# A change to a kernel

A Trainium2 kernel in raw Bass. Each change is traced through the code before it is run; then its result is given, and at the end why.

## The inputs

From the reference program:

~~~python
D_MODEL = 1024
BATCH = 1
SEQ = 512
DEPTH = 2
DEC_BATCH = 8
DEC_SEQ = 8
PAST_LEN = 512
PAGE_SIZE = 128
N_MIXERS = 2
N_NSA_LAYERS = (DEPTH + 1) // 2
N_GDN_LAYERS = DEPTH // 2
NSA_HEAD_DIM = 64
NSA_HEADS = D_MODEL // NSA_HEAD_DIM
NSA_KV_GROUPS = 4
NSA_Q_WIDTH = NSA_HEADS * NSA_HEAD_DIM
NSA_KV_WIDTH = NSA_KV_GROUPS * NSA_HEAD_DIM
NSA_N_KV = 6
NSA_CACHED = 4
NSA_IN = NSA_Q_WIDTH + NSA_N_KV * NSA_KV_WIDTH + 3 * NSA_HEADS
CMP_BLOCK = 32
CMP_STRIDE = 16
SEL_BLOCK = 64
SEL_TOP_N = 8
WINDOW = 512
NSA_Q_BLOCK = 64
FORCE_BONUS = 1e4
REL_BUCKETS = 32
REL_MAX_DIST = 128
GDN_HEAD_K = 128
GDN_HEAD_V = 128
GDN_QK_HEADS = D_MODEL // GDN_HEAD_K
GDN_V_HEADS = 2 * GDN_QK_HEADS
GDN_QK_W = GDN_QK_HEADS * GDN_HEAD_K
GDN_V_W = GDN_V_HEADS * GDN_HEAD_V
GDN_CONV = 4
GDN_CONV_CH = 2 * GDN_QK_W + GDN_V_W
GDN_IN = GDN_CONV_CH + GDN_V_W + 2 * GDN_V_HEADS
GDN_CHUNK = 64
FFN_HIDDEN = 4 * D_MODEL
RMS_EPS = 1e-6
NEG_INF = -1e30
~~~

The reference program's inputs, by name, type and shape:

~~~text
x_prompt: float32 [1, 512, 1024]
x_sample: float32 [8, 8, 1024]
cache_kv: float32 [1, 40, 128, 4, 4, 64]
cache_win: float32 [1, 8, 512, 2, 4, 64]
state_ssm: float32 [1, 8, 16, 128, 128]
state_conv: float32 [1, 8, 3, 4096]
page_table: int32 [8, 4]
rel_bias: float32 [32, 16]
norm_mix: float32 [2, 1024]
norm_ffn: float32 [2, 1024]
norm_final: float32 [1024]
nsa_w_in: float32 [1, 1024, 2608]
nsa_w_out: float32 [1, 1024, 1024]
nsa_cmp_w1: float32 [1, 2, 32, 64, 64]
nsa_cmp_w2: float32 [1, 2, 64, 64]
nsa_cmp_pe: float32 [1, 2, 32, 64]
gdn_w_in: float32 [1, 1024, 6176]
gdn_conv_w: float32 [1, 4, 4096]
gdn_a_log: float32 [1, 16]
gdn_dt_bias: float32 [1, 16]
gdn_norm_w: float32 [1, 128]
gdn_w_out: float32 [1, 2048, 1024]
ffn_w1: float32 [2, 1024, 4096]
ffn_w2: float32 [2, 4096, 1024]
~~~

## The kernel

This version passes the check below. Parts that the changes do not touch are left out, as marked.

~~~python
from contextlib import ExitStack
import numpy as np
import concourse.bass as bass
from concourse import mybir
F32 = mybir.dt.float32
I32 = mybir.dt.int32
ALU = mybir.AluOpType
ACT = mybir.ActivationFunctionType
AX = mybir.AxisListType.X
D = 1024
KD = D // 128
TP = 512
NSEQ, TD = 8, 8
TS = NSEQ * TD
# ... lines 15 to 33 left out
def constants():
    i = np.arange(128)[:, None]
    j = np.arange(128)[None, :]
    c = {}
    c["ident"] = (i == j)
    c["incl"] = (i <= j)
    c["after"] = (i > j)
    same = (i // 8 == j // 8)
    c["incl_seq"] = c["incl"] & same
    c["after_seq"] = c["after"] & same
    out = {k: v.astype(np.float32) for k, v in c.items()}
    i, j = i % 64, j[:, 0:64]
    for b in (2, 4, 8, 16, 32):
        m = (i // (2 * b) == j // (2 * b)) & ((i // b) % 2 == 1) & ((j // b) % 2 == 0)
        out[f"merge{b}"] = -m.astype(np.float32)
    out["pair_c"] = -((i // 2 == j // 2) & (i % 2 == 0) & (j % 2 == 1)).astype(np.float32)
    out["ident_c"] = (i == j).astype(np.float32)
    q = np.arange(128)[:, None, None] + 128 * np.arange(PT)[None, :, None]
    e = CST * np.arange(NC)[None, None, :] + CB - 1
    out["cmp_mask"] = (q >= e).astype(np.float32).reshape(128, PT * NC)
    r = np.arange(128)
    out["group_sum"] = ((r[:, None] // 32 == r[None, :] // 32) & (r[:, None] % 8 == r[None, :] % 8)).astype(np.float32)
    out["win_mask"] = np.where(np.arange(8)[None, :] <= (r % 8)[:, None], NEG, 0).astype(np.float32)
    out["blk_no"] = np.broadcast_to(np.arange(1, 9, dtype=np.float32), (128, 8))
    out["seq_of"] = ((r[:, None] // 8) == np.arange(8)[None, :]).astype(np.float32)
    out["seq_in_half"] = (r[:, None] // 8 % 4 == np.arange(4)[None, :]).astype(np.float32)
    c0, s0 = np.arange(128) * CST, np.arange(9) * 64
    ov = np.minimum(c0[:, None] + CB, s0[None] + 64) - np.maximum(c0[:, None], s0[None])
    out["overlap"] = np.maximum(ov, 0).astype(np.float32) / CB
    dist = DMAX - np.arange(LREV)
    n = np.maximum(dist, 0)
    large = 16 + (np.log(np.maximum(n, 1).astype(np.float32) / 16) / np.float32(np.log(8.0)) * 16).astype(np.int32)
    bucket = np.where(n < 16, n, np.minimum(large, 31))
    oh = np.zeros((128, LREV), np.float32)
# ... lines 68 to 84 left out
def release_semaphores(S, keep=()):
# ... lines 86 to 89 left out
    S.held = kept
# ... lines 91 to 106 left out
        self.S, self.kslots = S, kslots
# ... lines 108 to 113 left out
def dense_prefetch(sp, S, nxt, prev=None):
# ... lines 115 to 144 left out
def dense_products(pe, S, d, moving, scaled=None, between=None):
# ... lines 146 to 148 left out
    def group(it, g):
        for ks in range(d.kslots):
# ... lines 151 to 153 left out
            if isinstance(it, int):
                pe.wait_ge(d.loaded[slot], 16 * (it * uses + v // SLOTS + 1))
            else:
                pe.wait_ge(d.loaded[slot], it * (16 * uses) + 16 * (v // SLOTS + 1))
            for m in range(2):
                pair = 2 * (g % 2) + m
                if ks == 0:
                    pe.wait_ge(d.bank_free, it * (2 * gb) + 2 * g + m + 1)
# ... lines 162 to 176 left out
        for it in range(iters):
# ... lines 178 to 188 left out
def dense_chunks(eng, S, d, emit, after=None, ready=None):
# ... lines 190 to 196 left out
    def body(it, groups):
        for g in range(groups):
            for m in range(2):
                eng.wait_ge(made, it * (2 * gb) + 2 * g + m + 1 + base)
# ... lines 201 to 220 left out
def norm_scalar(act, S, n, arrived=None):
# ... lines 222 to 234 left out
def norm_vector(dve, S, n, between=None):
# ... lines 236 to 255 left out
        S.pages_in = S.sem("pages_in")
# ... lines 257 to 267 left out
def setup_bias_out(act, S, u):
    act.wait_ge(u.line_sb, 2)
    near, rows = S.near_dram[0:1, :], S.rows_dram[0:1, :]
    act.dma_start(bass.AP(near.tensor, 0, [[128 * NEAR, H], [NEAR, 128], [1, NEAR]]),
                 u.line[:, DMAX - 255:DMAX - 255 + NEAR].unsqueeze(1).broadcast_to([H, 128, NEAR])).then_inc(u.line_out, 16)
    act.dma_start(bass.AP(rows.tensor, 0, [[TD * ROW, H], [ROW + 1, TD], [1, PAST + 2 * TD - 1]]),
                 u.line[:, 0:PAST + 2 * TD - 1].unsqueeze(1).broadcast_to([H, TD, PAST + 2 * TD - 1])).then_inc(u.line_out, 16)
def setup_bias_back(sp, S, u):
    sp.wait_ge(u.line_out, 32)
    near, rows = S.near_dram[0:1, :], S.rows_dram[0:1, :]
# ... lines 278 to 313 left out
        mm = nc.tensor.matmul(S.pairs[:, 3, half, :], S.ones[:], sq[:, 0, half * HT:half * HT + HT], start=True, stop=True)
# ... lines 315 to 335 left out
def nsa_in_stage(S):
    nc = S.nc
    NS = NSEQ + 1
    STR = PAST // CST
# ... lines 340 to 354 left out
    with ExitStack() as ctx:
# ... lines 356 to 364 left out
        raw = [raw_a[:], S.x[:].rearrange("p k t -> p (k t)"), raw_b[:], raw_a[:]]
# ... lines 366 to 379 left out
        def _(sp):
# ... lines 381 to 383 left out
            sp.dma_start(S.x_dram[:], raw[1]).then_inc(x_out, 16)
# ... lines 385 to 524 left out
        def _(dve):
# ... lines 526 to 557 left out
            for u in range(4):
# ... lines 559 to 561 left out
                for g in range(2):
# ... lines 563 to 567 left out
                    if u in (0, 2):
                        at = NS * STR
# ... lines 570 to 581 left out
def prompt_attention_stage(S):
    nc = S.nc
    NJ = PT * 4
    with ExitStack() as ctx:
# ... lines 586 to 605 left out
        turned, turned_out, pv = sem("pa_turned"), sem("pa_turned_out"), sem("pa_pv")
        cmp_read, cstep, cexp, cready = sem("pa_cmp_read"), sem("pa_cstep"), sem("pa_cexp"), sem("pa_cready")
        cpv, o_done, o_out = sem("pa_cpv"), sem("pa_o_done"), sem("pa_o_out")
        S.kv_in = [sem(f"da_kv_in{b}") for b in range(KV_BUFFERS)]
# ... lines 610 to 620 left out
        slot, at = {}, 0
        for job in range(NJ):
# ... lines 623 to 629 left out
        chunk_no, at = {}, 0
# ... lines 631 to 644 left out
        def blocks_of(g):
            return [(0, i) for i in range(PT)] if g == 0 else (
                [(1, i) for i in range(1, PT)] if g == 1 else [(2, 2), (2, 3), (3, 3)])
# ... lines 648 to 660 left out
        def _(pe):
# ... lines 662 to 676 left out
            def qk(job, i):
# ... lines 678 to 694 left out
            def turn(job, g):
                for half in range(2):
# ... lines 697 to 704 left out
                    mm.then_inc(turned, 1)
            def cmp_turn(m):
                for half in range(2):
# ... lines 708 to 714 left out
                    mm.then_inc(turned, 1)
# ... lines 716 to 749 left out
        def _(act):
# ... lines 751 to 754 left out
            def exp(job, i):
                k = slot[job, i]
                for half in range(2):
                    act.wait_ge(maxed, unit(job, i, half))
                    if i == 0 and job >= 3:
                        act.wait_ge(turned, chunk_no[job - 3, half, 2] + 1)
# ... lines 761 to 766 left out
            def turned_copy(job, g):
                cols = 128 * len(blocks_of(g))
                to = pt_at(g)
                for half in range(2):
                    n = chunk_no[job, half, g]
                    act.wait_ge(turned, n + 1)
# ... lines 773 to 779 left out
            def cmp_turned(m):
                for half in range(2):
                    n = chunk_no["cmp", m, half]
                    act.wait_ge(turned, n + 1)
# ... lines 784 to 797 left out
        def _(dve):
# ... lines 799 to 841 left out
            def cmp_normal(m):
# ... lines 843 to 857 left out
                if m >= 1:
                    dve.wait_ge(turned, chunk_no["cmp", m - 1, 1] + 1)
# ... lines 860 to 909 left out
def decode_attention_stage(S):
# ... lines 911 to 914 left out
    with ExitStack() as ctx:
# ... lines 916 to 932 left out
        A, TB, TN, OB, XB = 0, 2, 4, 5, 7
        vec, q_set, newb_set, news_set = sem("da_vec"), sem("da_q_set"), sem("da_newb_set"), sem("da_news_set")
# ... lines 935 to 939 left out
        turned, turned_out, pv = sem("da_turned"), sem("da_turned_out"), sem("da_pv")
# ... lines 941 to 959 left out
        def _(pool):
# ... lines 961 to 970 left out
            def new_scores(w):
                n, br = WINDOWS[w]
                if w >= 3:
                    pool.wait_ge(turned, w - 2)
                g.tensor_copy(sc[w % 3][:, PAST:PAST + TS], news[:, n, br, :]).then_inc(tail, 1)
            def selection(n):
                if n >= 2:
                    pool.wait_ge(cached, WINDOWS.index((n - 2, 0)) + 1)
                g.tensor_tensor(rowb_sel[:, n % 2, :].rearrange("p (b t) -> p b t", t=64),
                                S.rowb[:, 0:PAST].rearrange("p (b t) -> p b t", t=64),
                                hit[:, n, :].unsqueeze(2).broadcast_to([128, NBLK, 64]), ALU.add).then_inc(sel_set, 1)
# ... lines 982 to 991 left out
        def _(pe):
# ... lines 993 to 1011 left out
            def qk(w):
# ... lines 1013 to 1021 left out
            def turn(w):
# ... lines 1023 to 1028 left out
                nc.tensor.transpose(S.ps[0:TS, TN, 0:128], sc[w % 3][:, PAST:PAST + TS], S.c("ident")).then_inc(turned, 1)
# ... lines 1030 to 1044 left out
            def turn_out(n):
# ... lines 1046 to 1048 left out
                nc.tensor.transpose(S.ps[:, XB, 0:128], o2[:].rearrange("p a d -> p (a d)"), S.c("ident")).then_inc(o_turned, 1)
# ... lines 1050 to 1083 left out
        def _(act):
# ... lines 1085 to 1096 left out
            def copies(w):
                act.wait_ge(turned, w + 1)
# ... lines 1099 to 1124 left out
        def _(dve):
# ... lines 1126 to 1131 left out
            def scores(w):
# ... lines 1133 to 1135 left out
                if w >= 3:
                    dve.wait_ge(turned, w - 2)
# ... lines 1138 to 1146 left out
            def combine(n):
                bank = S.ps[:, OB + n % 2, :]
# ... lines 1149 to 1173 left out
            for h in range(2):
                dve.wait_ge(new_mm, h + 1)
                v.tensor_tensor(news[:, 4 * h:4 * h + 4], S.ps[:, OB + h, :].rearrange("p (n b t) -> p n b t", n=4, b=2),
                                newb[:, 4 * h:4 * h + 4].unsqueeze(2).broadcast_to([128, 4, 2, TS]), ALU.add).then_inc(news_set, 1)
# ... lines 1178 to 1224 left out
        self.kind, self.part, self.index, self.units = kind, part, index, units
def mlp_blocks():
    blocks, u = [], 0
    for part in range(2):
# ... lines 1229 to 1236 left out
class Final:
    STARTS, WIDTHS = (0, 128, 256, 384, 448), (128, 128, 128, 64, 128)
    def __init__(self, S, x_sum, prod):
# ... lines 1240 to 1243 left out
        flat = S.ps[:].rearrange("p b c -> p (b c)")
        self.sum = lambda c: flat[:, 384 * c:384 * c + 1]
        self.sums = flat[:, 0:1920].rearrange("p (c t) -> p c t", c=5)[:, :, 0]
        self.rows = S.pairs[:, 1]
# ... lines 1248 to 1296 left out
        mm = total(c)
# ... lines 1298 to 1320 left out
        v.tensor_scalar(f.diag[:, c, 0:w], S.c("ident")[:, 0:w], f.columns(2)[:, c:c + 1], None, ALU.mult
                        ).then_inc(f.diagonal, 1)
# ... lines 1323 to 1339 left out
def mlp_stage(S, layer, index, nxt):
# ... lines 1341 to 1343 left out
    blocks = mlp_blocks()
# ... lines 1345 to 1350 left out
    with ExitStack() as ctx:
# ... lines 1352 to 1395 left out
        def _(pe):
            for n, blk in enumerate(blocks):
# ... lines 1398 to 1402 left out
                for p, begin, end in FIRST_DOWN_RUNS if opening else [(p, 0, pairs) for p in PRODUCTS]:
# ... lines 1404 to 1428 left out
                    for pair in range(begin, end):
                        if n == 0 and p == 1:
                            pe.wait_ge(weighted, pair + 1)
                        if blk.kind == "down" and blk.index == 0:
                            pe.wait_ge(hidden, 5 * (8 * blk.part + pair) + HIDDEN[p])
# ... lines 1434 to 1474 left out
        def _(pool):
# ... lines 1476 to 1491 left out
            for n, blk in enumerate(blocks):
# ... lines 1493 to 1505 left out
                else:
# ... lines 1507 to 1513 left out
                    g.tensor_tensor(x2, x2, u3[:, n % 2:n % 2 + 1, :].broadcast_to([128, 2, HT]), ALU.add).then_inc(x_added, 1)
# ... lines 1515 to 1517 left out
        def _(dve):
# ... lines 1519 to 1598 left out
            dve.wait_ge(c12, len(blocks))
            if final:
                final_vector(dve, S, final)
def add_seven_stage(S, name, pairs, q, nxt, room=None, back=None):
# ... lines 1603 to 1606 left out
    blocks = [range(per * i, per * i + per) for i in range(4)]
    block_of = lambda unit: unit // per
    with ExitStack() as ctx:
# ... lines 1610 to 1626 left out
        def moving(p, pair):
            at = q[:, pair // q.shape[2], pair % q.shape[2]]
# ... lines 1629 to 1647 left out
        def _(pe):
            for n, units in enumerate(blocks):
# ... lines 1650 to 1652 left out
                for p in order(n):
# ... lines 1654 to 1672 left out
                    for pair in range(pairs):
                        mm = nc.tensor.matmul(S.ps[:, base + BANK[p], 0:HT], stationary(p, units[pair // 4], pair % 4),
                                              moving(p, pair), start=pair == 0 and p in OPENS, stop=pair == pairs - 1,
                                              skip_group_check=True)
# ... lines 1677 to 1685 left out
        def _(pool):
            g = nc.gpsimd
            def sum_weights(n):
# ... lines 1689 to 1693 left out
                at = 4 * per * n
                for s in slots:
                    g.tensor_tensor(wsum[:, s, 0], quad[:, s, 2], quad[:, s, 3], ALU.add).then_inc(w_summed, 1)
                pool.wait_ge(w_summed, at + per)
# ... lines 1698 to 1701 left out
                pool.wait_ge(w_summed, at + 2 * per)
# ... lines 1703 to 1707 left out
            for n in range(4):
# ... lines 1709 to 1716 left out
                g.tensor_tensor(x2, x2, u3[:, n % 2:n % 2 + 1, :].broadcast_to([128, 2, HT]), ALU.add).then_inc(x_added, 1)
# ... lines 1718 to 1753 left out
def gdn_in_stage(S):
# ... lines 1755 to 1766 left out
    with ExitStack() as ctx:
# ... lines 1768 to 1797 left out
        gate_mm, gate_row, turned, gate, lut, cumsum_mm, zeroed = (
            sem(k) for k in ("gate_mm", "gate_row", "turned", "gate", "lut", "cumsum_mm", "zeroed"))
# ... lines 1800 to 1813 left out
        def _(sp):
# ... lines 1815 to 1817 left out
            sp.dma_start(params[:, 0, :], S.dram["gdn_a_log"].broadcast_to([128, GV])).then_inc(loaded, 16)
            sp.dma_start(params[:, 1, :], S.dram["gdn_dt_bias"].broadcast_to([128, GV])).then_inc(loaded, 16)
# ... lines 1820 to 1838 left out
        def _(pe):
            def after_block(n):
# ... lines 1841 to 1862 left out
                if n == TURN:
# ... lines 1864 to 1868 left out
                    mm.then_inc(turned, 1)
# ... lines 1870 to 1932 left out
        def _(act):
# ... lines 1934 to 1968 left out
            for n in range(NB + 4):
# ... lines 1970 to 1982 left out
                if n == SUMS + 1:
                    act.wait_ge(cumsum_mm, 1)
                    for at, dst in ((0, S.upto), (80, S.rest)):
                        a_.activation(dst[:, 0:PT, :], S.ps[:, base + 1, HT + at:HT + at + 64].rearrange("p (i h) -> p i h", h=GV),
                                      ACT.Exp).then_inc(lut, 1)
                        a_.activation(dst[0:TS, PT, :], S.ps[0:TS, base + 1, HT + at + 64:HT + at + 80], ACT.Exp).then_inc(lut, 1)
# ... lines 1989 to 2025 left out
        def _(pool):
# ... lines 2027 to 2039 left out
            def normalise(n):
                at = 2 * (n % 2)
# ... lines 2042 to 2083 left out
        def _(dve):
# ... lines 2085 to 2121 left out
            for n in range(NB + 4):
# ... lines 2123 to 2134 left out
                if n == TURN + 1:
                    dve.wait_ge(turned, 1)
# ... lines 2137 to 2182 left out
LEVELS = (2, 4, 8, 16, 32)
SEQ_LEVELS = (2, 4)
class Counted:
    def __init__(self, S, name, steps):
        self.order = {e: {step: i + 1 for i, step in enumerate(names)} for e, names in steps.items()}
        self.sem = {e: S.sem(f"{name}_{e}") for e in steps}
# ... lines 2189 to 2202 stand in the diff
def wait_step(eng, c, e, job, step=None):
    n = len(c.order[e])
    k = 0 if step is None else c.order[e][step]
    eng.wait_ge(c.sem[e], job * n + (n + k))
def compact(t, rows):
    return t[0:rows].rearrange("p j t -> p (j t)")[:, 0:256].rearrange("p (j t) -> p j t", j=4)
def flat(t, rows):
    return t[0:rows].rearrange("p j t -> p (j t)")[:, 0:4 * rows]
def head(t, j, rows):
    return flat(t, rows)[:, rows * j:rows * j + rows]
def halves(a):
    return a.rearrange("p (h t) -> p h t", h=2)
def seq_total(S, hg, j):
    return S.total_seq[:, :, bass.ds(hg * 4 + j, 1)].broadcast_to([128, NSEQ, 128])
def gdn_stage(S):
    nc = S.nc
    zd, out_d = S.dense["gdn_z"], S.dense["gdn_out"]
    with ExitStack() as ctx:
# ... lines 2221 to 2223 left out
        zs = sb("silu_z", [128, 4, T])
        small = sb("gdn_small", [128, 2, 3, 4])
        names = ("a", "t", "tt", "u", "qk", "qdec", "kb", "vb", "kdec")
        tiles = sb("gdn_tiles", [128, 2, len(names), 4, 128])
        buf = [{k: tiles[:, p, n] for n, k in enumerate(names)} for p in range(2)]
        wide = [{k: b[k].rearrange("p j t -> p (j t)") for k in names} for b in buf]
        inverse = tiles[:, :, names.index("tt")]
        turned = lambda b, rows: wide[b]["t"][0:rows, 256:512].rearrange("p (j t) -> p j t", j=4)
        raw = lambda b, rows: compact(buf[b]["kdec"], rows)
        seq_state = S.x[:].rearrange("p k t -> p (k t)")[:, 0:4 * NSEQ * 128].rearrange("p (j n v) -> p j n v", j=4, n=NSEQ)
        zm = sb("gdn_zm", [128, NSEQ, 128])
        ue = [buf[1][k][0:TS] for k in ("vb", "qk")]
        C = [Counted(S, f"gdn_tile{p}", tile_steps(LEVELS)) for p in range(2)]
        Q = Counted(S, "gdn_seq", tile_steps(SEQ_LEVELS))
        N = [Counted(S, f"gdn_norm{p}", NORM_STEPS) for p in range(2)]
        NQ = Counted(S, "gdn_norm_seq", NORM_STEPS)
        xn_ready, z_out, gated = sem("gdn_xn_ready"), sem("gdn_z_out"), sem("gdn_gated")
        upper_zero = sem("gdn_upper_zero")
        state_out, seq_in, seq_out = sem("gdn_state_out"), sem("gdn_seq_in"), sem("gdn_seq_out")
        S.seq_stored = (seq_out, 64)
# ... lines 2244 to 2247 left out
        rows_of = lambda c: TS if c is Q else 128
        blocks_of = lambda c: 1 if c is Q else 2
        levels_of = lambda c: SEQ_LEVELS if c is Q else LEVELS
        def before(b, hg, pr):
            if pr == 0:
                return (Q, hg - 1) if b == 0 else (C[1], 2 * hg - 1)
            return (C[b], 2 * hg) if pr == 1 else (C[b], 2 * hg + 1)
        def norms_before(hg, pr):
            if pr == 0:
                return [(NQ, Q, 0, hg - 1)] if hg else []
            return [(N[b], C[b], b, 2 * hg + pr - 1) for b in range(2)]
        def jobs(hg, pr):
            if pr == 2:
                return [(Q, 0, PT, hg)]
            return [(C[b], b, 2 * pr + b, 2 * hg + pr) for b in range(2)]
        def norm_at(n, hg_, pr_):
            if n is NQ:
# ... lines 2265 to 2286 left out
        def _(pool):
            g = nc.gpsimd
            def g_rows(c, b, i, job, hg, pr):
                rows = rows_of(c)
                prev, pj = before(b, hg, pr)
                wait_step(pool, prev, "pe", pj, "value" if prev is Q else "kcum")
                mask = S.c("incl_seq" if c is Q else "incl")[0:rows, 0:rows].unsqueeze(1).broadcast_to([rows, 4, rows])
# ... lines 2294 to 2299 stand in the diff
                wait_step(pool, c, "vec", job, "qk0")
                wait_step(pool, c, "act", job, "upto")
                done(g.tensor_tensor(w, w, qkv[:, 0:2, 128 * i:128 * i + rows].unsqueeze(2).broadcast_to([128, 2, 2, rows]),
                                     ALU.mult), c, "pool")
            def query_key(c, b, job):
                rows = rows_of(c)
                w = flat(buf[b]["qk"], rows).rearrange("p (j t) -> p j t", j=4)
                mask = S.c("incl_seq" if c is Q else "incl")[0:rows, 0:rows].unsqueeze(1).broadcast_to([rows, 4, rows])
                wait_step(pool, c, "vec", job, "qk0")
# ... lines 2309 to 2314 left out
                    g.tensor_tensor(o, o, zs[:, c], ALU.mult).then_inc(gated, 1)
            for c in (*C, Q):
                pool.sem_inc(c.sem["pool"], len(c.order["pool"]))
            for c, b, i, job in jobs(0, 0):
                g_rows(c, b, i, job, 0, 0)
            g.memset(zm[:], 0.0).then_inc(zm_zero, 1)
# ... lines 2321 to 2326 stand in the diff
                        query_decay(c, b, i, job, qkv)
                    if hg == 0 and pr == 0:
                        for k in range(KD):
                            g.tensor_tensor(S.xn[:, k], S.xn[:, k], S.rstd[:, 1], ALU.mult).then_inc(xn_ready, 1)
                    if hg and pr == 0:
                        gate(hg - 1)
                    nh, np_ = (hg, pr + 1) if pr < 2 else (hg + 1, 0)
                    if nh < 4:
                        for c, b, i, job in reversed(jobs(nh, np_)):
                            g_rows(c, b, i, job, nh, np_)
                wait_step(pool, Q, "pe", hg, "value")
# ... lines 2338 to 2343 left out
        def _(pe):
            ident = S.c("ident")
            def tile_products(c, b, i, job, hg, pr, qkv):
                rows = rows_of(c)
                tok = slice(128 * i, 128 * i + rows)
                bank = lambda k: S.ps[0:rows, 4 * b + k, :]
# ... lines 2350 to 2356 left out
                for j in range(4):
                    mm = nc.tensor.transpose(bank(0)[:, 128 * j:128 * j + 128], qkv[:, 4 + j, tok], ident)
# ... lines 2359 to 2361 left out
                for j in range(2):
                    nc.tensor.matmul(bank(2)[:, rows * j:rows * j + rows], qkv[:, 2 + j, tok], qkv[:, 2 + j, tok],
                                     start=True, stop=True)
                for j in range(2):
                    mm = nc.tensor.matmul(bank(2)[:, rows * (2 + j):rows * (3 + j)], qkv[:, 2 + j, tok], qkv[:, j, tok],
                                          start=True, stop=True)
                done(mm, c, "pe")
            def tile_front(c, b, i, job, hg, pr, qkv):
                rows, blocks = rows_of(c), blocks_of(c)
                tok = slice(128 * i, 128 * i + rows)
                bank = lambda k: S.ps[0:rows, 4 * b + k, :]
                B, w = buf[b], 4 * rows
                t, tt, u = compact(B["t"], rows), turned(b, rows), compact(B["u"], rows)
                after = S.c("after_seq" if c is Q else "after")
                prev, pj = before(b, hg, pr)
                a = lambda j, r, s: flat(B["a"], rows)[64 * r:64 * r + 64, rows * j + 64 * s:rows * j + 64 * s + 64]
                part = lambda x, j, r: x[64 * r:64 * r + 64, j, :]
                to = lambda k, j, r: S.ps[64 * r:64 * r + 64, 4 * b + k, 64 * j:64 * j + 64]
                wait_step(pe, c, "pool", job, "g_rows")
                wait_step(pe, prev, "act", pj, "kcum")
                if b and pr == 0 and hg:
                    pe.wait_ge(z_out, 4 * hg)
                done(nc.tensor.matmul(bank(3)[:, 0:w], after[0:rows, 0:rows], flat(B["t"], rows), start=True, stop=True), c, "pe")
                wait_step(pe, c, "act", job, "vb")
# ... lines 2386 to 2397 stand in the diff
                for j in range(2):
                    mm = nc.tensor.transpose(bank(3)[:, 256 + 128 * j:384 + 128 * j], qkv[:, 2 + j, tok], ident)
                done(mm, c, "pe")
                yield
                levels = levels_of(c)
                for n, lv in enumerate(levels):
# ... lines 2404 to 2407 left out
                    for j in range(4):
                        for r in range(blocks):
                            mm = nc.tensor.matmul(to(0, j, r), a(j, r, r), part(t, j, r), start=True, stop=True)
                    done(mm, c, "pe")
                    yield
# ... lines 2413 to 2418 stand in the diff
                    else:
# ... lines 2420 to 2426 stand in the diff
                            mm = nc.tensor.matmul(to(2, j, r), part(u, j, r), part(tt, j, r), start=True, stop=True)
                    done(mm, c, "pe")
                    yield
                if c is not Q:
                    wait_step(pe, c, "vec", job, "i32")
                    for j in range(4):
                        mm = nc.tensor.matmul(to(0, j, 1), a(j, 0, 1), part(t, j, 0), start=True, stop=True)
# ... lines 2434 to 2436 left out
                    for j in range(4):
                        mm = nc.tensor.matmul(to(2, j, 0), part(u, j, 1), part(tt, j, 1), start=True, stop=True)
# ... lines 2439 to 2442 left out
                    for j in range(4):
                        mm = nc.tensor.matmul(S.ps[:, 4 * b + 3, 128 * j:128 * j + 128], B["kb"][:, j, :], inverse[:, b, j, :],
                                              start=True, stop=True)
                    done(mm, c, "pe")
                else:
                    wait_step(pe, c, "act", job, "kdec")
                    wait_step(pe, c, "vec", job, f"it{levels[-1]}")
                    for j in range(4):
                        mm = nc.tensor.matmul(S.ps[:, 4 * b + 3, 64 * j:64 * j + 64], B["kb"][0:64, j, :], part(tt, j, 0),
# ... lines 2452 to 2454 left out
            def tile_back(c, b, i, job):
                B = buf[b]
                bank = lambda k: S.ps[:, 4 * b + k, :]
                col = lambda j: slice(128 * j, 128 * j + 128)
                for j in range(4):
                    mm = nc.tensor.matmul(bank(0)[:, col(j)], inverse[:, b, j, :], B["vb"][:, j, :], start=j == 0, stop=i == 0,
                                          skip_group_check=True)
                if i:
# ... lines 2463 to 2465 left out
                    for j in range(4):
                        mm = nc.tensor.matmul(bank(0)[:, col(j)], B["a"][:, j, :], state[:, j, :], start=False, stop=True,
                                              skip_group_check=True)
                    done(mm, c, "pe")
                    wait_step(pe, c, "pool", job, "qdec")
                    for j in range(4):
                        mm = nc.tensor.matmul(bank(1)[:, col(j)], B["qdec"][:, j, :], state[:, j, :], start=j == 0,
                                              stop=False, skip_group_check=True)
# ... lines 2474 to 2482 left out
                    mm = nc.tensor.matmul(bank(2)[:, col(j)], B["kdec"][:, j, :], B["u"][:, j, :], start=True, stop=True)
                done(mm, c, "pe")
                wait_step(pe, c, "pool", job, "qk")
                for j in range(4):
                    mm = nc.tensor.matmul(bank(1)[:, col(j)], B["qk"][:, j, :], B["u"][:, j, :], start=i == 0, stop=True,
                                          skip_group_check=True)
# ... lines 2489 to 2525 left out
            for hg in range(4):
# ... lines 2527 to 2552 left out
                B = buf[0]
# ... lines 2554 to 2566 left out
                wait_step(pe, Q, "vec", hg, "u")
                wait_step(pe, Q, "pool", hg, "qk")
                for j in range(4):
                    mm = nc.tensor.matmul(S.ps[TS:128, 1, 128 * j:128 * j + 128], head(B["qk"], j, TS), B["u"][0:TS, j, :],
                                          start=False, stop=True, skip_group_check=True)
# ... lines 2572 to 2579 left out
                        mm = nc.tensor.matmul(S.ps[:, 2 * h, :], B["kdec"][r, j, :],
                                              ue[j % 2][r].rearrange("p n v -> p (n v)"), start=True, stop=True)
# ... lines 2582 to 2585 left out
                pe.sem_inc(Q.sem["pe"], 1)
                fill(32)
                if hg < 3:
                    for c, b, i, job in jobs(hg + 1, 0):
# ... lines 2590 to 2592 left out
        def _(act):
            a_ = nc.scalar
            def tile_front(c, b, i, job, hg, pr):
                rows = rows_of(c)
                B, w = buf[b], 4 * rows
# ... lines 2598 to 2600 left out
                if b and pr == 0:
                    wait_step(act, Q, "pe", hg)
                done(a_.activation(B["vb"][0:rows].rearrange("p j v -> p (j v)"), S.ps[0:rows, 4 * b, :], ACT.Copy), c, "act")
# ... lines 2604 to 2606 left out
                done(a_.activation(flat(B["u"], rows), S.ps[0:rows, 4 * b + 3, 0:w], ACT.Exp), c, "act")
                wait_step(act, c, "pe", job, "upto_row")
                done(a_.activation(wide[b]["qdec"][:, 0:w], S.ps[:, 4 * b, 0:w], ACT.Exp), c, "act")
                yield
                wait_step(act, c, "pe", job, "inv_turned")
                done(a_.activation(compact(B["t"], rows), S.ps[0:rows, 4 * b + 3, 0:256].rearrange("p (j t) -> p j t", j=4),
                                   ACT.Copy), c, "act")
                yield
            def scaled_keys(c, b, i, job, hg, pr, name, factor):
                rows = rows_of(c)
                wait_step(act, c, "pe", job, "turned")
                if name == "kb":
                    for n, _, nb, nj in norms_before(hg, pr):
# ... lines 2620 to 2626 stand in the diff
                    k = a_.activation(buf[b][name][0:rows, j, :], S.ps[0:rows, 4 * b + 3, 256 + 128 * (j // 2):384 + 128 * (j // 2)],
                                      ACT.Copy, scale=factor[0:rows, i, 4 * hg + j:4 * hg + j + 1])
                done(k, c, "act")
            def tile_end(c, b, job):
                B = buf[b]
                wait_step(act, c, "vec", job, "it32")
                for r in range(2):
                    h = slice(64 * r, 64 * r + 64)
                    done(a_.activation(inverse[h, b, :, h], turned(b, 128)[h], ACT.Copy), c, "act")
# ... lines 2636 to 2641 left out
            def square(n, c, b, nj):
                r = slice(TS, 128) if n is NQ else slice(0, 128)
                wait_step(act, c, "pe", nj, "out")
                done(a_.activation(buf[b]["kb"][r].rearrange("p j v -> p (j v)"), S.ps[r, 4 * b + 1, :], ACT.Square), n, "act")
            def root(n, b, nj):
                r = slice(TS, 128) if n is NQ else slice(0, 128)
                wait_step(act, n, "vec", nj, "mean")
                done(a_.activation(small[r, b, 0, :], small[r, b, 1, :], ACT.Sqrt), n, "act")
            def out(n, b, nj, hg, pr):
                h, i = norm_at(n, hg, pr)
                w = TS if n is NQ else 128
# ... lines 2653 to 2656 left out
            for c in (*C, Q, *N, NQ):
# ... lines 2658 to 2664 left out
            for hg in range(4):
                for pr in range(3):
# ... lines 2667 to 2679 left out
                    for name, factor in (("kb", S.upto), ("kdec", S.rest)):
                        for c, b, i, job in jobs(hg, pr):
                            scaled_keys(c, b, i, job, hg, pr, name, factor)
                    if pr < 2:
                        ends = [tile_end(c, b, job) for c, b, i, job in jobs(hg, pr)]
# ... lines 2685 to 2687 left out
                wait_step(act, Q, "pe", hg, "kcum")
# ... lines 2689 to 2695 left out
                act.sem_inc(Q.sem["act"], 1)
                for c in range(4):
                    silu_z(hg, c)
            square(NQ, Q, 0, 3)
            root(NQ, 0, 3)
            out(NQ, 0, 3, 4, 0)
# ... lines 2702 to 2708 stand in the diff
                prev, pj = before(b, hg, pr)
                wait_step(dve, c, "act", job, "decay")
                wait_step(dve, c, "pe", job, "kk")
                wait_step(dve, prev, "pe", pj, "value")
                for j in range(4):
                    done(v.scalar_tensor_tensor(out=head(B["a"], j, rows), in0=S.ps[0:rows, 4 * b + 2, rows * (j // 2):rows * (j // 2) + rows],
                                                scalar=S.beta[0:rows, i, 4 * hg + j:4 * hg + j + 1], in1=head(B["u"], j, rows),
                                                op0=ALU.mult, op1=ALU.mult), c, "vec")
                wait_step(dve, c, "vec", job, "a3")
                for r in range(blocks_of(c)):
# ... lines 2719 to 2730 stand in the diff
                prev, pj = before(b, hg, pr)
                if prev is not Q:
                    wait_step(dve, prev, "pe", pj, "out")
                if pr == 0:
                    wait_step(dve, Q, "pe", hg)
                qk = S.ps[0:rows, 4 * b + 2, 2 * rows:4 * rows].rearrange("p (a t) -> p a t", a=2).unsqueeze(2).broadcast_to([rows, 2, 2, rows])
                done(v.tensor_tensor(pairs(flat(B_(b, "qk"), rows)), qk, pairs(flat(B_(b, "u"), rows)), ALU.mult), c, "vec")
            B_ = lambda b, k: buf[b][k]
            def merge(c, b, i, job, hg, pr):
                rows = rows_of(c)
                B = buf[b]
                t, tt, u = compact(B["t"], rows), turned(b, rows), compact(B["u"], rows)
                bank = lambda k: S.ps[0:rows, 4 * b + k, 0:256].rearrange("p (j t) -> p j t", j=4)
                levels = levels_of(c)
                for n, lv in enumerate(levels):
                    wait_step(dve, c, "pe", job, f"p{lv}")
                    if n == 0:
                        wait_step(dve, c, "vec", job, "qk0")
                    done(v.tensor_tensor(u, bank(0), S.c(f"merge{lv}")[0:rows].unsqueeze(1).broadcast_to([rows, 4, 64]), ALU.mult),
                         c, "vec")
                    yield
                    wait_step(dve, c, "pe", job, f"q{lv}")
# ... lines 2753 to 2759 stand in the diff
                if c is not Q:
                    wait_step(dve, c, "pe", job, "p64")
                    done(v.tensor_scalar(u[64:128], bank(0)[64:128], -1.0, None, ALU.mult), c, "vec")
                    yield
            def norm_sum(n, b, nj):
                r = slice(TS, 128) if n is NQ else slice(0, 128)
                wait_step(dve, n, "act", nj, "square")
                done(v.tensor_reduce(small[r, b, 0, :], buf[b]["kb"][r], AX, ALU.add), n, "vec")
                yield
                wait_step(dve, n, "vec", nj, "square_sum")
                done(v.tensor_scalar(small[r, b, 1, :], small[r, b, 0, :], 1.0 / 128, EPS, ALU.mult, ALU.add), n, "vec")
# ... lines 2771 to 2775 left out
                done(v.tensor_tensor(buf[b]["kb"][r], S.ps[r, 4 * b + 1, :].rearrange("p (j v) -> p j v", j=4),
                                     small[r, b, 2, :].unsqueeze(2).broadcast_to([r.stop - r.start, 4, 128]), ALU.mult), n, "vec")
                yield
            def tile_back(c, b, i, job, hg):
                bank = lambda k: S.ps[:, 4 * b + k, :].rearrange("p (j v) -> p j v", j=4)
                wait_step(dve, c, "pe", job, "value")
                done(v.tensor_tensor(buf[b]["u"][:], bank(0), S.beta[:, i, 4 * hg:4 * hg + 4].unsqueeze(2).broadcast_to([128, 4, 128]),
# ... lines 2783 to 2787 left out
                for j in range(4):
                    if i == 0:
                        done(v.tensor_copy(state[:, j, :], bank(2)[:, j, :]), c, "vec")
                    else:
                        done(v.scalar_tensor_tensor(out=state[:, j, :], in0=state[:, j, :], scalar=S.total[:, i, 4 * hg + j:4 * hg + j + 1],
                                                    in1=bank(2)[:, j, :], op0=ALU.mult, op1=ALU.add), c, "vec")
            v.memset(inverse[64:128, :, :, 0:64], 0.0).then_inc(upper_zero, 1)
            for c in (*C, Q, *N, NQ):
                dve.sem_inc(c.sem["vec"], len(c.order["vec"]))
            for hg in range(4):
                for pr in range(3):
                    tail = [norm_sum(n, b, nj) for n, _, b, nj in norms_before(hg, pr)]
                    for _ in range(2):
                        for f in tail:
# ... lines 2802 to 2809 stand in the diff
                    for c, b, i, job in jobs(hg, pr):
                        query_key(c, b, job, hg, pr)
                    merges = [merge(c, b, i, job, hg, pr) for c, b, i, job in jobs(hg, pr)]
                    for _ in merges[0]:
                        for f in merges[1:]:
                            next(f)
                    if pr < 2:
                        for c, b, i, job in jobs(hg, pr):
                            tile_back(c, b, i, job, hg)
                B = buf[0]
                dve.wait_ge(zm_zero, 1)
                wait_step(dve, Q, "pool", hg, "qdec")
                qd = wide[0]["qdec"]
# ... lines 2823 to 2826 left out
                wait_step(dve, Q, "pe", hg, "value")
                done(v.tensor_tensor(B["u"][0:TS], S.ps[0:TS, 1, :].rearrange("p (j v) -> p j v", j=4),
                                     S.beta[0:TS, PT, 4 * hg:4 * hg + 4].unsqueeze(2).broadcast_to([TS, 4, 128]), ALU.mult), Q, "vec")
                wait_step(dve, Q, "vec", hg, "u")
                def by_sequence(j):
                    dve.wait_ge(ue_used, hg * 4 + j + 1)
                    v.tensor_tensor(ue[j % 2], B["u"][0:TS, j:j + 1, :].broadcast_to([TS, 4, 128]),
                                    S.c("seq_in_half")[0:TS, :].unsqueeze(2).broadcast_to([TS, 4, 128]), ALU.mult).then_inc(ue_set, 1)
# ... lines 2835 to 2837 left out
                for j in range(4):
# ... lines 2839 to 2841 left out
                    for h in range(2):
                        dve.wait_ge(seq_mm, hg * 8 + 2 * j + h + 1)
                        part = seq_state[:, j, 4 * h:4 * h + 4, :]
# ... lines 2845 to 2853 left out
    S = Tiles()
    S.nc, S.dram, S.out = nc, dram, out
    with ExitStack() as ctx:
        S.held = []
        S.sem = lambda name: new_semaphore(S, name)
        sb = lambda name, shape, dt=F32: ctx.enter_context(nc.sbuf_tensor(name, shape, dt))
        S.ps = ctx.enter_context(nc.psum_tensor("ps", [128, 8, 512], F32))
        S.pairs = S.ps[:].rearrange("p (a b) c -> p a b c", b=2)[:, :, :, 0:HT]
        S.x = sb("x", [128, KD, T])
        S.xn = sb("xn", [128, KD, T])
        S.ring = sb("ring", [128, SLOTS, 8 * 256])
        S.rstd = sb("rstd", [128, 2, T])
        S.ones = sb("ones", [128, 128])
        S.eps = sb("eps", [128, 1])
        S.cst = sb("cst", [128, dram["cst"].shape[1]])
        S.c = lambda name: S.cst[:, CCOL[name][0]:CCOL[name][1]]
        S.normw = sb("normw", [128, 5 * KD])
        S.near_dram = nc.dram_tensor("near_scratch", [H * 128, NEAR], F32)
        S.rows_dram = nc.dram_tensor("rows_scratch", [H * TD, ROW + 1], F32)
        S.gate_dram = nc.dram_tensor("gate_scratch", [TS, 3 * H], F32)
        S.x_dram = nc.dram_tensor("x_scratch", [128, KD * T], F32)
        S.dense = DenseStages(S, {"nsa_in": 1, "gdn_z": 1})
# ... lines 2876 to 2957 left out
    rows = np.zeros((2, DH, 2, 2, CST // 2, 8), np.float32)
# ... lines 2959 to 3014 left out
~~~

## The check

Each version is built for the chip and then run in the instruction-level simulator with its race detector on. The run must end, and the outputs must be finite and agree with the reference within bounds. A version can fail by a data race, a semaphore race, a deadlock, NaN or inf, wrong values, a read of memory that it has not written, or a refusal by the build. The simulator fills memory that was never written with NaN and refuses most reads of bytes that still belong to an earlier tile.

## Change 1, to the kernel above

~~~diff
--- before.py
+++ after.py
@@ -2189,14 +2189,14 @@
 def tile_steps(levels):
     seq = levels == SEQ_LEVELS
     pe = ["vturn", "kk", "diff", "upto_row", "inv_turned", "turned"]
-    vec = ["a0", "a1", "a2", "a3", "it0"] + ([] if seq else ["it1"]) + ["it", "qk0"]
+    vec = ["a0", "a1", "a2", "a3", "it0"] + ([] if seq else ["it1"]) + ["qk0"]
     for n, b in enumerate(levels):
         pe += [f"p{b}", f"q{b}"]
         vec += [f"u{b}"] + ([] if seq and b == levels[-1] else [f"i{b}"]) + [f"it{b}"]
     pe += ["kcum", "value", "out", "state"] if seq else ["p64", "q64", "kcum", "value", "state_read", "state", "out"]
     vec += ["u"] if seq else ["u64", "u", "state0", "state1", "state2", "state3"]
     act = ["vb", "decay", "upto", "inv", "kb", "kdec"] + ([] if seq else ["first", "high", "low"]) + ["kcum"]
-    return {"pe": pe, "vec": vec, "act": act, "pool": ["g_rows", "qk", "qdec"]}
+    return {"pe": pe, "vec": vec, "act": act, "pool": ["g_rows", "it", "qk", "qdec"]}
 NORM_STEPS = {"pe": ["out_turned"], "vec": ["square_sum", "mean", "rstd", "normed"], "act": ["square", "root", "out"]}
 def done(instr, c, e):
     instr.then_inc(c.sem[e], 1)
@@ -2294,6 +2294,12 @@
                 done(g.tensor_tensor(flat(buf[b]["t"], rows).rearrange("p (j t) -> p j t", j=4), mask,
                                      S.gdec[0:rows, i, 4 * hg:4 * hg + 4].unsqueeze(2).broadcast_to([rows, 4, rows]),
                                      ALU.mult), c, "pool")
+            def with_diagonal(c, b, job):
+                rows = rows_of(c)
+                wait_step(pool, c, "pe", job, "upto_row")
+                wait_step(pool, c, "vec", job, "it0" if c is Q else "it1")
+                done(g.tensor_tensor(turned(b, rows), raw(b, rows),
+                                     S.c("ident_c")[0:rows].unsqueeze(1).broadcast_to([rows, 4, 64]), ALU.add), c, "pool")
             def query_decay(c, b, i, job, qkv):
                 rows = rows_of(c)
                 w = wide[b]["qdec"][:, 0:4 * rows].rearrange("p (a e t) -> p a e t", a=2, e=2)
@@ -2321,6 +2327,8 @@
             for hg in range(4):
                 qkv = S.gq[:, 8 * hg:8 * hg + 8]
                 for pr in range(3):
+                    for c, b, i, job in jobs(hg, pr):
+                        with_diagonal(c, b, job)
                     for c, b, i, job in jobs(hg, pr):
                         query_key(c, b, job)
                     for c, b, i, job in jobs(hg, pr):
@@ -2386,12 +2394,15 @@
                 done(nc.tensor.matmul(S.ps[:, 4 * b, 0:w], S.ones[0:rows, :], flat(B["t"], rows), start=True, stop=True), c, "pe")
                 yield
                 wait_step(pe, c, "act", job, "decay")
+                eye = lambda r: ident[64 * r:64 * r + 64, 64 * r:64 * r + 64]
+                for r in range(blocks):
+                    nc.tensor.matmul(S.ps[64 * r:64 * r + 64, 4 * b + 3, 0:256], eye(r),
+                                     eye(r).unsqueeze(1).broadcast_to([64, 4, 64]), start=True, stop=False, skip_group_check=True)
                 wait_step(pe, c, "vec", job, "it0" if c is Q else "it1")
                 for j in range(4):
                     for r in range(blocks):
-                        eye = ident[64 * r:64 * r + 64, 64 * r:64 * r + 64]
-                        nc.tensor.matmul(to(3, j, r), part(raw(b, rows), j, r), eye, start=True, stop=False)
-                        mm = nc.tensor.matmul(to(3, j, r), eye, eye, start=False, stop=True)
+                        mm = nc.tensor.matmul(to(3, j, r), part(raw(b, rows), j, r), eye(r), start=False, stop=True,
+                                              skip_group_check=True)
                 done(mm, c, "pe")
                 yield
                 wait_step(pe, c, "act", job, "inv")
@@ -2413,6 +2424,7 @@
                     wait_step(pe, c, "vec", job, f"u{lv}")
                     if n == 0:
                         wait_step(pe, c, "vec", job, "qk0")
+                        wait_step(pe, c, "pool", job, "it")
                         for m, _, mb, mj in norms_before(hg, pr):
                             if mb == b:
                                 wait_step(pe, m, "act", mj, "out")
@@ -2420,7 +2432,7 @@
                         wait_step(pe, c, "vec", job, f"it{levels[n - 1]}")
                     if not (c is Q and n == 1):
                         for j in range(4):
-                            for r in range(blocks):
+                            for r in range(1 if lv == LEVELS[-1] else blocks):
                                 nc.tensor.matmul(to(1, j, r), part(tt, j, r), part(u, j, r), start=True, stop=True)
                     for j in range(4):
                         for r in range(blocks):
@@ -2620,7 +2632,7 @@
                         if nb == b:
                             wait_step(act, n, "pe", nj, "out_turned")
                 else:
-                    wait_step(act, c, "vec", job, "it")
+                    wait_step(act, c, "pool", job, "it")
                     if pr == 0:
                         wait_step(act, Q, "pe", hg)
                 for j in range(4):
@@ -2702,7 +2714,6 @@
         @block.vector
         def _(dve):
             v = nc.vector
-            ident_c = S.c("ident_c")
             def front(c, b, i, job, hg, pr):
                 rows = rows_of(c)
                 B = buf[b]
@@ -2719,12 +2730,6 @@
                     h = slice(64 * r, 64 * r + 64)
                     done(v.tensor_tensor(raw(b, rows)[h], flat(B["a"], rows).rearrange("p (j t) -> p j t", j=4)[h, :, h],
                                          S.c("pair_c")[h].unsqueeze(1).broadcast_to([64, 4, 64]), ALU.mult), c, "vec")
-            def front_end(c, b, job):
-                rows = rows_of(c)
-                wait_step(dve, c, "vec", job, "it0" if c is Q else "it1")
-                wait_step(dve, c, "pe", job, "upto_row")
-                done(v.tensor_tensor(turned(b, rows), raw(b, rows),
-                                     ident_c[0:rows].unsqueeze(1).broadcast_to([rows, 4, 64]), ALU.add), c, "vec")
             def query_key(c, b, job, hg, pr):
                 rows = rows_of(c)
                 pairs = lambda x: x.rearrange("p (a e t) -> p a e t", a=2, e=2)
@@ -2753,7 +2758,8 @@
                     if n == 0:
                         wait_step(dve, c, "act", job, "inv")
                     if not (c is Q and n == 1):
-                        done(v.tensor_tensor(t, t, bank(1), ALU.add), c, "vec")
+                        h = slice(0, 64 if lv == LEVELS[-1] else rows)
+                        done(v.tensor_tensor(t[h], t[h], bank(1)[h], ALU.add), c, "vec")
                     done(v.tensor_tensor(tt, tt, bank(2), ALU.add), c, "vec")
                     wait_step(dve, c, "vec", job, f"it{lv}")
                     yield
@@ -2802,8 +2808,6 @@
                             next(f)
                     for c, b, i, job in jobs(hg, pr):
                         front(c, b, i, job, hg, pr)
-                    for c, b, i, job in jobs(hg, pr):
-                        front_end(c, b, job)
                     for _ in range(2):
                         for f in tail:
                             next(f)
~~~

### Trace

1. The diff, hunk by hunk.
- H1: step "it" leaves the "vec" list and enters the "pool" list after "g_rows"; touches C[0], C[1], Q semaphores.
- H2: new Pool `with_diagonal`: reads `raw` (tile "kdec", columns 0:256) and `ident_c`, writes `turned` (tile "t", columns 256:512).
- H3: it is called first in each `pr` trip, before `query_key`.
- H4: PE writes the identity into bank 4b+3, columns 0:256, with one matmul per r (moving operand broadcast, step 0), then accumulates `raw` transposed with start=False.
- H5: PE waits on pool "it" at level n=0.
- H6: at lv=32 the bank 4b+1 product is made for r=0 only.
- H7: ACT "kdec" waits on pool "it".
- H8, H9, H11: `ident_c`, `front_end` and its call leave DVE.
- H10: at lv=32 DVE adds bank(1) to `t` on partitions 0:64 only.

2. Semaphore counts. Pool now has n=4 steps: g_rows 1, it 2, qk 3, qdec 4. The prime is `len(c.order["pool"])` = 4, so job 0 "it" is met at 6 and job 3 "it" at 18. Per job Pool increments in the order g_rows (issued at the end of the trip before), `with_diagonal`, `query_key`, `query_decay`, which matches the list. On DVE one `done` goes and one name goes: a0..a3, it0, it1, qk0 stay aligned, and the prime uses `len`. PE still has one `done` for "inv_turned". H10 keeps one `done` for i32. All counts agree.

3. Can the new waits close a cycle? `with_diagonal` waits for pe "upto_row" and vec "it1". "upto_row" needs pool g_rows, issued earlier on Pool, and act "vb". "it1" needs act "decay", pe "kk" and the earlier job's "value"; that earlier job's Pool steps precede this trip on Pool. Neither needs anything Pool issues later. PE's q2 and ACT's "kdec" wait on a step that so can be reached. For hg≥1, `gate(hg-1)` sits after `with_diagonal`, in the same trip as before. The PE wait `z_out >= 4*hg` depends on ACT `silu_z(hg-1)`; what that waits for is left out. `query_key` already blocked Pool ahead of `gate` on vec "qk0", which follows "it1" on DVE, so only "upto_row" is new ahead of it, and `front_end` made "qk0" depend on that before. No new cycle.

4. The Pool write to `turned`. Both operands are SBUF and fp32, legal for GpSimd. `raw` is written by it0/it1, covered by the wait. For rows=128, `flat(B["t"])` spans columns 0:512, read by the PE "diff" and "upto_row" matmuls and written by g_rows; the wait on "upto_row" covers both, since the Trainium skill, "TensorE: Matmul & The Clock Gate", states that matmuls complete in program order. Earlier readers of `tt`: ACT "first" and "high" of an earlier C job precede PE "kcum", which g_rows waits for when prev is not Q; when prev is Q, g_rows waits for PE "value", which follows Q's reads. For Q, columns 256:512 lie outside `flat` (0:256); "upto_row" follows `wait_step(pe, prev, "act", pj, "kcum")`, after the earlier job's reads. ACT "inv" writes columns 0:256, disjoint. Closed.

5. Readers of `turned` and writers of `raw`. PE q2 reads `tt` after the new H5 wait. DVE `tt + bank(2)` waits for pe q2, so follows "it". ACT "kdec" overwrites `raw` after pool "it" and after pe "turned", which follows "inv_turned", the PE reader of `raw`. Each access has its wait.

6. Waits that go with `front_end`: vec "it1" and pe "upto_row" no longer precede DVE `query_key`. It reads bank 4b+2 (pe "kk") and `u` (act "decay"), both waited for in `front`. It writes tile "qk" after the waits on prev "out" and on Q, still printed. It1 reads `a` and writes `raw`, neither touched by qk0. In `merge`, the write to `u` waits for qk0, and the read of bank(0) waits for p2. Pool `query_decay` writes "qdec" after act "upto". Nothing rested on the removed waits.

7. H4, ordering. The identity matmul writes bank 4b+3 after act "decay", which is the reader of the "diff" result there; it now precedes the wait on "it1", but DVE `front` reads bank 4b+2 only. No engine touches bank 4b+3 until "inv_turned".

8. H4, written bits. The Trainium skill, "PSUM — Partial Sum Buffer", states that a first matmul clears the bits of the bank on the quadrants it writes. r=0 clears and sets partitions 0:64, columns 0:256; r=1 does so on 64:128. No later start=True intervenes, so each `to(3,j,r)` adds raw transposed onto the identity: the same sum as before. Shapes: K=64, M=64, N=4×64=256, within a bank. That page warns that different row tiles must not write one bank × quadrant at once; r=0 and r=1 write quadrants 0-1 and 2-3, disjoint. For Q only r=0 runs. The later "turned" transposes into columns 256:512 follow act "inv". On a step-0 moving operand the Trainium skill does not say; partitions come from dim 0, which steps one row, and free steps are 0 and 1.

9. H6 and H10. At lv=32, `t[64:128]` misses its last update. Who reads it? After the levels, p64 reads `part(t, j, 0)` only, after vec "i32", and q64 reads `u` and `tt`. `tile_end` copies from `turned`. So the stale half is dead until g_rows overwrites it. `tt` is updated for both r, unchanged. DVE reads bank(1)[0:64], which is exactly what r=0 writes; both `t` operands start at partition 0. At lv=32 p32 still reads both halves of `t` from level 16. For Q the levels are 2 and 4, so `h` = 0:64 = rows. At lv=2 and 16 for C, h = 0:128 with both r written.

10. The it32 increment follows i32 on DVE; `mm` with the q32 increment is the last `to(2, ...)` matmul, after the shortened `to(1, ...)` group. The wait covers both banks.

11. Weighing. Counts agree, no cycle appears, values are unchanged. The riskiest new access is the Pool write to columns 256:512 of "t", closed by `wait_step(pool, c, "pe", job, "upto_row")` before and `wait_step(pe, c, "pool", job, "it")` after. The residual doubt is a build refusal of the broadcast moving operand, which the printed lines do not show. The version is expected to pass.

Verdict before the run: it passes the check (chance of passing: 80 in 100).

### Result

The version passed the check. It also gave the right result on a Trainium2 chip.

## Why change 1 passed

A near version failed with a data race:

~~~text
RaceCondition: Serialization hazard (Pool instruction with Q7 core 4 reading SBUF partitions 64-79 then Pool instruction with Q7 core 0 reading SBUF partitions 64-79): the earlier instruction is Pool instruction #614 and engine Pool is only synchronized with Pool instructions through #613 when the current instruction issues; two Q7 cores both reading, or both writing, the same 16 SBUF partitions at the same time can corrupt data and hang the Pool engine (seen on trn2 hardware). Make the Pool engine wait for the earlier instruction's completion before it issues the current one.
Earlier instruction:
[cut]
~~~

From that version to this one (the hunks that bear on the fault; 6 others are left out):

~~~diff
--- before.py
+++ after.py
@@ -2230,6 +2230,5 @@
         inverse = tiles[:, :, names.index("tt")]
         turned = lambda b, rows: wide[b]["t"][0:rows, 256:512].rearrange("p (j t) -> p j t", j=4)
-        raw = lambda b, rows: flat(buf[b]["kdec"], rows)
-        last_it = lambda c: "it0" if c is Q else "it1"
+        raw = lambda b, rows: compact(buf[b]["kdec"], rows)
         seq_state = S.x[:].rearrange("p k t -> p (k t)")[:, 0:4 * NSEQ * 128].rearrange("p (j n v) -> p j n v", j=4, n=NSEQ)
         zm = sb("gdn_zm", [128, NSEQ, 128])
@@ -2299,10 +2298,7 @@
                 rows = rows_of(c)
                 wait_step(pool, c, "pe", job, "upto_row")
-                wait_step(pool, c, "vec", job, "raw")
-                blocks = raw(b, rows).rearrange("p (j t) -> p j t", j=4)
-                for r in range(blocks_of(c)):
-                    h = slice(64 * r, 64 * r + 64)
-                    done(g.tensor_tensor(turned(b, rows)[h], blocks[h, :, h],
-                                         S.c("ident_c")[h].unsqueeze(1).broadcast_to([64, 4, 64]), ALU.add), c, "pool")
+                wait_step(pool, c, "vec", job, "it0" if c is Q else "it1")
+                done(g.tensor_tensor(turned(b, rows), raw(b, rows),
+                                     S.c("ident_c")[0:rows].unsqueeze(1).broadcast_to([rows, 4, 64]), ALU.add), c, "pool")
             def query_decay(c, b, i, job, qkv):
                 rows = rows_of(c)
@@ -2732,6 +2727,8 @@
                                                 op0=ALU.mult, op1=ALU.mult), c, "vec")
                 wait_step(dve, c, "vec", job, "a3")
-                done(v.tensor_tensor(raw(b, rows).rearrange("p (j t) -> p j t", j=4), flat(B["a"], rows).rearrange("p (j t) -> p j t", j=4),
-                                     S.c("pair")[0:rows, 0:rows].unsqueeze(1).broadcast_to([rows, 4, rows]), ALU.mult), c, "vec")
+                for r in range(blocks_of(c)):
+                    h = slice(64 * r, 64 * r + 64)
+                    done(v.tensor_tensor(raw(b, rows)[h], flat(B["a"], rows).rearrange("p (j t) -> p j t", j=4)[h, :, h],
+                                         S.c("pair_c")[h].unsqueeze(1).broadcast_to([64, 4, 64]), ALU.mult), c, "vec")
             def query_key(c, b, job, hg, pr):
                 rows = rows_of(c)
~~~

The weakest place was the new Pool instruction in `with_diagonal`. It is one `g.tensor_tensor(turned(b, rows), raw(b, rows), ...)` whose operands all start at partition 0, as do those of `g_rows` and `query_decay`.

The deciding rule comes from the message: two Q7 cores must not both read, or both write, the same 16 partitions without a wait between their instructions. Cores are counted from the operand's start partition. With start 0 throughout, partitions 64-79 stay with core 4. The Trainium skill, "GPSIMD Engine Reference", adds that consecutive Pool instructions are no barrier between cores.

The near version looped `h = slice(64 * r, 64 * r + 64)` on Pool. At r=1 the operands start at partition 64, so core 0 reads 64-79, as the message says. The earlier instruction, #614, is cut from the message. It is likely `g_rows` of `C[1]`, which spans 128 partitions from 0. The wait on "upto_row" of `C[0]` implies only the `g_rows` of `C[0]`, likely #613. That hazard is real on trn2; no chip run of the near version is shown.

The passing version keeps the split into halves on VectorE, which has no Q7 cores. There `raw(b, rows)[h]` fills `compact(buf[b]["kdec"], rows)`, so Pool reads both diagonal blocks in one instruction.

The trace in hindsight. Steps 2 to 5 and 9 decided it; the counts 6 and 18 recompute as 0·4+4+2 and 3·4+4+2.

Step 4 closed the Pool instruction on its waits alone and never compared its start partition with its Pool neighbours, the risk the near version shows.

Step 3 (`z_out`), step 4 (ACT "first" before PE "kcum") and step 9 (no later reader of `t[64:128]`) rested partly on left-out lines. Step 8 used only the bank × quadrant form; that page also quotes a whole-bank rule for row tiles.

The build accepted the step-0 moving operand, and the chip run gave the right result with it.

To carry over. When an instruction is moved onto Pool, compare the start partition of its operands with those of the Pool instructions around it. Where the starts differ over shared partitions, look for a wait that covers the earlier instruction's completion, even if both only read.
